# A change to a kernel

A Trainium2 kernel in Tile for eight cores. Each change is traced through the code before it is run; then its result is given, and at the end why.

## The inputs

From the reference program:

~~~python
D_MODEL = 1024
BATCH = 1
SEQ = 256
DEPTH = 1
MIX_WIDTH = D_MODEL
HEAD_DIM = 64
ATTN_WIDTH = MIX_WIDTH // 2
N_ATTN_HEADS = ATTN_WIDTH // HEAD_DIM
CONV_WIDTH = MIX_WIDTH - ATTN_WIDTH
CONV_GROUPS = 8
CONV_KERNEL = 31
MOBA_BLOCK = 256
MOBA_TOPK = 3
Q_CHUNK = 32
N_BUCKETS = 32
MAX_DISTANCE = 1024
FFN_HIDDEN = 2816
FFN_CONV = 3
EPS = 1e-6
NEG = -1e30
kernel_name = "hymba_moba_conformer_convffn_adaln"
_drawn_inputs = setup_float32
def setup_float32(seed: int = 0) -> dict:
    key = jax.random.key(0)
    ks = jax.random.split(key, 20)
    D, F = D_MODEL, FFN_HIDDEN
    n_in = 3 * ATTN_WIDTH + 2 * CONV_WIDTH
    nrm = jax.random.normal
    f32 = jnp.float32
    return {
        "x": nrm(ks[0], (BATCH, SEQ, D), f32),
        "c": nrm(ks[1], (BATCH, D), f32),
        "rel_bias": 0.5 * nrm(ks[2], (N_ATTN_HEADS, N_BUCKETS), f32),
        "ada_w": 0.5 * D ** -0.5 * nrm(ks[3], (DEPTH, D, 6 * D), f32),
        "ada_b": 0.02 * nrm(ks[4], (DEPTH, 6 * D), f32),
        "norm1_g": 1.0 + 0.05 * nrm(ks[5], (DEPTH, D), f32),
        "w_in": D ** -0.5 * nrm(ks[6], (DEPTH, D, n_in), f32),
        "q_norm_g": 1.0 + 0.05 * nrm(ks[7], (DEPTH, HEAD_DIM), f32),
        "k_norm_g": 1.0 + 0.05 * nrm(ks[8], (DEPTH, HEAD_DIM), f32),
        "conv_dw_w": CONV_KERNEL ** -0.5 * nrm(ks[9], (DEPTH, CONV_KERNEL, CONV_WIDTH), f32),
        "conv_dw_b": 0.02 * nrm(ks[10], (DEPTH, CONV_WIDTH), f32),
        "conv_norm_g": 1.0 + 0.05 * nrm(ks[11], (DEPTH, CONV_WIDTH), f32),
        "conv_norm_b": 0.02 * nrm(ks[12], (DEPTH, CONV_WIDTH), f32),
        "w_out": MIX_WIDTH ** -0.5 * nrm(ks[13], (DEPTH, MIX_WIDTH, D), f32),
        "norm2_g": 1.0 + 0.05 * nrm(ks[14], (DEPTH, D), f32),
        "w_up": D ** -0.5 * nrm(ks[15], (DEPTH, D, 2 * F), f32),
        "ffn_dw_w": FFN_CONV ** -0.5 * nrm(ks[16], (DEPTH, FFN_CONV, 2 * F), f32),
        "ffn_dw_b": 0.02 * nrm(ks[17], (DEPTH, 2 * F), f32),
        "w_down": F ** -0.5 * nrm(ks[18], (DEPTH, F, D), f32),
    }
def setup_float32(seed=0):
    import zlib
    import numpy as np
    out = dict(_drawn_inputs(seed))
    spreads = {}
    factors = {'rel_bias': 2.933,
     'ada_b': 2.775,
     'norm1_g': 6.585,
     'q_norm_g': 8.0,
     'k_norm_g': 8.0,
     'conv_dw_b': 8.0,
     'conv_norm_g': 7.189,
     'conv_norm_b': 29.733,
     'norm2_g': 3.757,
     'ffn_dw_b': 8.0}
    for name, (base, spread) in spreads.items():
        noise = np.random.default_rng([zlib.crc32(name.encode()), seed]).standard_normal(out[name].shape)
        drawn = base * np.exp(spread * noise) if base else spread * noise
        out[name] = __import__('jax').numpy.asarray(drawn.astype(out[name].dtype))
    for name, factor in factors.items():
        out[name] = (out[name] * factor).astype(out[name].dtype)
    return out
def setup_inputs():
    return {k: jnp.asarray(v).astype(jnp.bfloat16) for k, v in setup_float32(0).items()}
~~~

## The kernel

This version passes the check below.

~~~python
import numpy as np
import concourse.bass as bass
from concourse import mybir
AF = mybir.ActivationFunctionType
ALU = mybir.AluOpType
AX = mybir.AxisListType
BF = mybir.dt.bfloat16
FH = mybir.dt.float16
F32 = mybir.dt.float32
ALL8 = ("core_a", "core_b", "hbm")
BUCKET_STARTS = [0, 1, 2, 3, 4, 5, 6, 7, 8, 9, 10, 11, 12, 13, 14, 15, 16, 21, 27, 35, 46, 59, 77, 99, 128, 166, 216]
EPS = 1e-6
def input_shard_spec():
    return {
        "c": (None, ALL8),
        "rel_bias": (ALL8, None),
        "ada_w": (None, ALL8, None),
        "conv_dw_w": (None, None, ALL8),
        "conv_dw_b": (None, ALL8),
        "conv_norm_g": (None, ALL8),
        "conv_norm_b": (None, ALL8),
        "w_out": (None, None, ALL8),
        "w_down": (None, ALL8, None),
    }
def _onehot():
    import ml_dtypes
    oh = np.zeros((33, 384), np.float32)
    starts = np.array(BUCKET_STARTS)
    for j in range(384):
        d = j - 127
        oh[int(np.searchsorted(starts, d, side="right")) - 1 if d >= 0 else 32, j] = 1.0
    return oh.astype(ml_dtypes.bfloat16)
def _eye():
    import ml_dtypes
    return np.eye(128, dtype=np.float32).astype(ml_dtypes.bfloat16)
def kernel(tc, ins, outs):
    nc = tc.nc
    out = outs[0]
    V, S, G, T, SP = nc.vector, nc.scalar, nc.gpsimd, nc.tensor, nc.sync
    pid = SP.partition_id()
    oh_dram = nc.inline_tensor(_onehot(), name="t5_onehot")
    rank_dram = nc.inline_tensor(np.repeat(np.eye(8, dtype=np.float32)[:, None, :], 128, axis=1), name="rank_onehot")
    eye_dram = nc.inline_tensor(_eye(), name="eye128")
    ET = mybir.EngineType
    with tc.sbuf_pool(name="sb", bufs=1) as sb, tc.psum_pool(name="ps", bufs=1) as pp, tc.tile_pool(name="dr", bufs=1, space=bass.MemoryType.DRAM) as dr:
        with tc.manual_schedule(engines={ET.PE, ET.Activation, ET.DVE, ET.Pool, ET.SP}):
            body(tc, ins, out, V, S, G, T, SP, pid, sb, pp, dr, oh_dram, rank_dram, eye_dram)
def body(tc, ins, out, V, S, G, T, SP, pid, sb, pp, dr, oh_dram, rank_dram, eye_dram):
    def st(shape, dt, name):
        return sb.tile(shape, dt, name=name)
    def mm(name):
        return pp.tile([128, 512], F32, name=name, tag="mm", bufs=6)
    def sm(name):
        return pp.tile([128, 512], F32, name=name, tag="sm", bufs=2)
    def after(inst, *earlier):
        for e in earlier:
            tc.add_manual_dep(inst.ins, e.ins.name, mybir.DependencyInfo(mybir.DependencyClass.Sync, mybir.DependencyReason.DATA), reason="order")
        return inst
    c_t = st([128, 1], BF, "c_t")
    ada = st([128, 6144], BF, "ada")
    x_t = st([128, 2, 1024], BF, "x_t")
    eyeb = st([128, 128], BF, "eyeb")
    win = st([128, 8, 5, 64], BF, "win")
    stg1 = st([56, 128], BF, "stg1")
    stgA = st([16, 128], BF, "stgA")
    stgB = st([13, 128], BF, "stgB")
    stg3 = st([4, 704], BF, "stg3")
    oh = st([33, 384], BF, "oh")
    relc = st([33, 1], BF, "relc")
    rk = st([128, 8], F32, "rk")
    xo = st([128, 2, 128], BF, "xo")
    wout = st([128, 8, 128], BF, "wout")
    wup = st([128, 8, 2, 352], BF, "wup")
    wdn = st([128, 3, 1024], BF, "wdn")
    m1s = st([128, 16], F32, "m1s")
    m1r = st([128, 8, 16], F32, "m1r")
    m2s = st([128, 32], F32, "m2s")
    m2r = st([128, 8, 32], F32, "m2r")
    ys = st([128, 256], BF, "ys")
    yr = st([128, 8, 256], BF, "yr")
    zs = st([128, 256], BF, "zs")
    zr = st([128, 8, 256], BF, "zr")
    qs = st([128, 2], F32, "qs")
    qr = st([128, 8, 2], F32, "qr")
    CH = ((0, 96), (96, 96), (192, 64))
    PT = ((0, 192), (192, 64))
    hs = [st([128, 8, n], BF, f"hs{i}") for i, (_, n) in enumerate(CH)]
    hr = [st([128, 8, n], BF, f"hr{i}") for i, (_, n) in enumerate(CH)]
    fs = [st([n, 128], BF, f"fs{i}") for i, (_, n) in enumerate(CH)]
    fr = [st([n, 8, 128], BF, f"fr{i}") for i, (_, n) in enumerate(CH)]
    onef = st([128, 256], FH, "onef")
    V.memset(onef[:], 1.0)
    V.memset(relc[32:33, :], -1e30)
    V.memset(stgA[0:1, 0:64], 0.0)
    V.memset(stgB[:], 0.0)
    SP.dma_start(out=ada[:, 0:1024], in_=ins["ada_w"][0, :, 0:1024])
    S.dma_start(out=c_t[:], in_=ins["c"][0].rearrange("(p o) -> p o", o=1))
    S.preload_act_table_set("natural_log_exp_and_others")
    SP.dma_start(out=ada[:, 1024:2048], in_=ins["ada_w"][0, :, 1024:2048])
    S.dma_start(out=x_t[:, 0, :], in_=ins["x"][0, 0:128, :])
    SP.dma_start(out=x_t[:, 1, :], in_=ins["x"][0, 128:256, :])
    wi = ins["w_in"][0].rearrange("(k p) (j n) -> p k j n", p=128, j=5)[:, :, :, bass.ds(pid * 64, 64)]
    S.dma_start(out=eyeb[:], in_=eye_dram[:])
    S.dma_start(out=stg1[0:48, :], in_=ins["ada_b"][0].rearrange("(r f) -> r f", f=128))
    SP.dma_start(out=win[:, :, 2, :], in_=wi[:, :, 1, :])
    G.dma_start(out=stg1[48:56, :], in_=ins["norm1_g"][0].rearrange("(r f) -> r f", f=128))
    G.dma_start(out=oh[:], in_=oh_dram[:])
    G.dma_start(out=relc[0:32, :], in_=ins["rel_bias"][0].rearrange("(p o) -> p o", o=1))
    G.dma_start(out=stgA[0:1, 64:128], in_=ins["conv_dw_w"][0, 0:1, :])
    G.dma_start(out=stgA[1:16, :].rearrange("s (two c) -> s two c", two=2), in_=ins["conv_dw_w"][0, 1:31, :].rearrange("(s two) c -> s two c", two=2))
    fpar = st([128, 6, 4], F32, "fpar")
    mhalf = st([128, 2], F32, "mhalf")
    G.memset(fpar[:], 0.0)
    G.memset(mhalf[:], -0.5)
    o64 = st([128, 64], BF, "o64")
    bd = st([128, 128], BF, "bd")
    oneb = st([128, 128], BF, "oneb")
    ok1 = st([128, 1], BF, "ok1")
    epst = st([128, 1], F32, "epst")
    lnb = st([128, 1], F32, "lnb")
    lsc = st([128, 1], F32, "lsc")
    ainp = st([128, 288], FH, "ainp")
    V.memset(epst[:], EPS)
    V.memset(oneb[:], 1.0)
    V.memset(o64[:], 1.0 / 64)
    V.memset(ok1[:], 1.0 / 1024)
    V.memset(ainp[:, 0:32], 0.0)
    V.memset(bd[:], 0.0)
    V.memset(bd[0:64, 0:64], 1.0 / 64)
    V.memset(lnb[0:64, :], EPS)
    V.memset(lnb[64:128, :], 1.0)
    V.memset(lsc[0:64, :], -0.5)
    V.memset(lsc[64:128, :], -1.0)
    def warm(n, w=256):
        p = mm("warm")
        for _ in range(n):
            T.matmul(p[:, 0:w], lhsT=onef[:, 0:128], rhs=onef[:, 0:w], start=True, stop=True)
    with tc.collective(
        replica_groups=[list(range(8))],
        shared_outs=[m1r[:], m2r[:], yr[:], zr[:], qr[:], *[t[:] for t in hr], *[t[:] for t in fr]],
        sems=14,
    ) as cc:
        sems = cc.sems
        def send(dst, src, i):
            n = cc.remote_dma_broadcast_einops(dst, src, remote_sem=sems[i], repeat="R p f -> S p R f")
            cc.wait_inc(sems[i], n, acquire=[dst])
        ce = st([128, 1], F32, "ce")
        cs = st([128, 1], FH, "cs")
        S.activation(ce[:], c_t[:], AF.Exp, scale=-1.0)
        V.tensor_scalar(out=ce[:], in0=ce[:], scalar1=1.0, scalar2=None, op0=ALU.add)
        V.reciprocal(ce[:], ce[:])
        V.tensor_tensor(out=cs[:], in0=c_t[:], in1=ce[:], op=ALU.mult)
        warm(14)
        psm = sm("psm")
        for i in range(16):
            T.matmul(psm[:, i:i + 1], lhsT=ada[:, i * 128:(i + 1) * 128], rhs=cs[:], start=True, stop=True)
        warm(6)
        m1 = V.tensor_copy(m1s[:], psm[:, 0:16])
        send(m1r[:], m1s[:], 0)
        after(SP.dma_start(out=win[:, :, 3, :], in_=wi[:, :, 4, :]), m1)
        SP.dma_start(out=win[:, :, 0, :], in_=wi[:, :, 0, :])
        SP.dma_start(out=win[:, :, 1, :], in_=wi[:, :, 3, :])
        SP.dma_start(out=win[:, :, 4, :], in_=wi[:, :, 2, :])
        G.dma_start(out=stgB[0:1, 0:64], in_=ins["q_norm_g"][:])
        G.dma_start(out=stgB[1:2, 0:64], in_=ins["k_norm_g"][:])
        G.dma_start(out=stgB[2:3, 64:128], in_=ins["conv_dw_b"][:])
        G.dma_start(out=stgB[3:4, 64:128], in_=ins["conv_norm_g"][:])
        G.dma_start(out=stgB[4:5, 64:128], in_=ins["conv_norm_b"][:])
        ps4 = sm("ps4")
        T.matmul(ps4[:, 0:384], lhsT=relc[:, 0:1].broadcast_to([33, 128]), rhs=oh[:], start=True, stop=True)
        par = st([128, 56], F32, "par")
        hpA = st([128, 16], BF, "hpA")
        cen = st([128, 64], FH, "cen")
        ps1 = sm("ps1")
        T.matmul(ps1[:, 64:80], lhsT=stgA[:], rhs=eyeb[0:16, 0:16], start=True, stop=True)
        T.matmul(ps1[:, 0:56], lhsT=stg1[:], rhs=eyeb[0:56, 0:56], start=True, stop=True)
        warm(10)
        sq = st([128, 2, 512], BF, "sq")
        sv = st([128, 2, 512], BF, "sv")
        ss = st([128, 2, 2], F32, "ss")
        rx = st([128, 2], F32, "rx")
        dgx = st([128, 2, 128], FH, "dgx")
        for a in range(2):
            S.activation(sq[:, a, :], x_t[:, a, 0:512], AF.Square, accum_out=ss[:, 0, a:a + 1])
            V.scalar_tensor_tensor(out=sv[:, a, :], in0=x_t[:, a, 512:1024], scalar=1.0, in1=x_t[:, a, 512:1024], op0=ALU.mult, op1=ALU.mult, accum_out=ss[:, 1, a:a + 1])
        tb = st([128, 384], BF, "tb")
        S.activation(tb[:], ps4[:, 0:384], AF.Copy)
        tdr = dr.tile([128 * 384], BF, name="tdr")
        SP.dma_start(out=tdr[:].rearrange("(p f) -> p f", f=384), in_=tb[:])
        V.tensor_tensor(out=rx[:], in0=ss[:, 0, :], in1=ss[:, 1, :], op=ALU.add)
        V.tensor_copy(par[:], ps1[:, 0:56])
        S.activation(rx[:], rx[:], AF.Ln, scale=1.0 / 1024, bias=epst[:])
        S.activation(rx[:], rx[:], AF.Exp, scale=-0.5)
        mod = st([128, 48], F32, "mod")
        s1 = st([128, 8], F32, "s1")
        V.tensor_reduce(out=mod[:, 0:16], in_=m1r[:].rearrange("p r c -> p c r"), op=ALU.add, axis=AX.X)
        for a in range(2):
            V.tensor_scalar(out=dgx[:, a, :], in0=eyeb[:], scalar1=rx[:, a:a + 1], scalar2=None, op0=ALU.mult)
        V.tensor_tensor(out=mod[:, 0:16], in0=mod[:, 0:16], in1=par[:, 0:16], op=ALU.add)
        V.scalar_tensor_tensor(out=s1[:], in0=mod[:, 8:16], scalar=1.0, in1=par[:, 48:56], op0=ALU.add, op1=ALU.mult)
        V.tensor_copy(hpA[:], ps1[:, 64:80])
        for h in range(2):
            V.tensor_scalar(out=cen[h * 64:(h + 1) * 64, :], in0=eyeb[h * 64:(h + 1) * 64, h * 64:(h + 1) * 64], scalar1=-1.0 / 64, scalar2=None, op0=ALU.add)
        V.tensor_copy(bd[64:128, 64:128], eyeb[64:128, 64:128])
        cw = st([128, 16, 64], FH, "cw")
        G.tensor_tensor(out=cw[:], in0=cen[:].rearrange("p (o b) -> p o b", o=1).broadcast_to([128, 16, 64]), in1=hpA[:].rearrange("p (a o) -> p a o", o=1).broadcast_to([128, 16, 64]), op=ALU.mult)
        pst = [mm(f"pst{g}") for g in range(4)]
        for k in range(8):
            for a in range(2):
                T.matmul(pst[k // 2][:, (k % 2) * 256 + a * 128:(k % 2) * 256 + (a + 1) * 128], lhsT=x_t[:, a, k * 128:(k + 1) * 128], rhs=dgx[:, a, :], start=True, stop=True)
        xn = st([128, 8, 256], FH, "xn")
        for k in range(8):
            src = pst[k // 2][:, (k % 2) * 256:(k % 2 + 1) * 256]
            if k // 2 % 2 == 0:
                V.tensor_scalar(out=xn[:, k, :], in0=src, scalar1=s1[:, k:k + 1], scalar2=mod[:, k:k + 1], op0=ALU.mult, op1=ALU.add)
            else:
                S.activation(xn[:, k, :], src, AF.Identity, scale=s1[:, k:k + 1], bias=mod[:, k:k + 1])
        SP.dma_start(out=ada[:, 2048:4096], in_=ins["ada_w"][0, :, 2048:4096])
        SP.dma_start(out=stgB[5:13, :], in_=ins["norm2_g"][0].rearrange("(r f) -> r f", f=128))
        wo = ins["w_out"][0]
        SP.dma_start(out=wout[0:64, :, :], in_=wo[0:512, :].rearrange("(r p) n -> p r n", p=64))
        SP.dma_start(out=stg3[0:3, :].rearrange("k (j n) -> k j n", j=2), in_=ins["ffn_dw_w"][0].rearrange("k (j n) -> k j n", j=2)[:, :, bass.ds(pid * 352, 352)])
        SP.dma_start(out=stg3[3:4, :].rearrange("k (j n) -> k j n", j=2), in_=ins["ffn_dw_b"][:].rearrange("k (j n) -> k j n", j=2)[:, :, bass.ds(pid * 352, 352)])
        biasT = st([128, 256], BF, "biasT")
        SP.dma_start(out=biasT[:], in_=tdr[127:127 + 128 * 383].rearrange("(p f) -> p f", f=383)[:, 0:256])
        SP.dma_start(out=ada[:, 4096:6144], in_=ins["ada_w"][0, :, 4096:6144])
        SP.dma_start(out=wout[64:128, :, :], in_=wo[512:1024, :].rearrange("(r p) n -> p r n", p=64))
        SP.dma_start(out=rk[:], in_=rank_dram[bass.ds(pid, 1), :, :].rearrange("o p f -> p (o f)"))
        SP.dma_start(out=xo[:], in_=ins["x"][0].rearrange("(a p) d -> p a d", p=128)[:, :, bass.ds(pid * 128, 128)])
        wu = ins["w_up"][0].rearrange("(k p) (j n) -> p k j n", p=128, j=2)[:, :, :, bass.ds(pid * 352, 352)]
        SP.dma_start(out=wup[:, :, 1, :], in_=wu[:, :, 1, :])
        SP.dma_start(out=wup[:, :, 0, :], in_=wu[:, :, 0, :])
        psK, psQ = mm("psK"), mm("psQ")
        def proj(ps, lo, ks):
            for k in ks:
                T.matmul(ps[:, 0:256], lhsT=win[:, k, lo:lo + 2, :].rearrange("p a b -> p (a b)"), rhs=xn[:, k, :], start=(k == 0), stop=(k == 7))
        ke = st([128, 256], BF, "ke")
        rke = st([128, 256], F32, "rke")
        sqq = st([64, 256], BF, "sqq")
        rq = st([64, 256], F32, "rq")
        qk = st([64, 2, 256], FH, "qk")
        e1 = st([128, 256], F32, "e1")
        for k in range(0, 8, 2):
            proj(psK, 2, range(k, k + 2))
            warm(1, 128)
        S.activation(e1[64:128, :], psK[64:128, 0:256], AF.Exp, scale=-1.0)
        S.activation(ke[0:64, :], psK[0:64, 0:256], AF.Square)
        V.tensor_scalar(out=ke[64:128, :], in0=e1[64:128, :], scalar1=1e30, scalar2=None, op0=ALU.min)
        proj(psQ, 0, range(5))
        pmK = sm("pmK")
        T.matmul(pmK[:, 0:256], lhsT=bd[:], rhs=ke[:], start=True, stop=True)
        S.activation(rke[:], pmK[:, 0:256], AF.Ln, bias=lnb[:])
        proj(psQ, 0, range(5, 8))
        S.activation(sqq[:], psQ[0:64, 0:256], AF.Square)
        S.activation(rke[:], rke[:], AF.Exp, scale=lsc[:])
        psm2 = sm("psm2")
        for i in range(16):
            T.matmul(psm2[:, i:i + 1], lhsT=ada[:, 2048 + i * 128:2048 + (i + 1) * 128], rhs=cs[:], start=True, stop=True)
        warm(2)
        pmQ = sm("pmQ")
        T.matmul(pmQ[0:64, 0:256], lhsT=o64[0:64, :], rhs=sqq[:], start=True, stop=True)
        S.activation(rq[:], pmQ[0:64, 0:256], AF.Ln, bias=epst[0:64, :])
        S.activation(rq[:], rq[:], AF.Exp, scale=-0.5)
        hpB = st([128, 13], F32, "hpB")
        ps2 = sm("ps2")
        gq = st([64, 1], F32, "gq")
        cvb = st([128, 1], FH, "cvb")
        cbb = st([128, 1], F32, "cbb")
        T.matmul(ps2[:, 0:13], lhsT=stgB[:], rhs=eyeb[0:13, 0:13], start=True, stop=True)
        V.tensor_copy(m2s[:, 0:16], psm2[:, 0:16])
        V.tensor_tensor(out=ainp[64:128, 30:286], in0=psQ[64:128, 0:256], in1=rke[64:128, :], op=ALU.mult)
        V.tensor_tensor(out=ainp[0:64, 31:287], in0=psQ[64:128, 0:256], in1=rke[64:128, :], op=ALU.mult)
        psV = mm("psV")
        v_t = st([128, 2, 64], BF, "v_t")
        for a in range(2):
            for k in range(8):
                T.matmul(psV[:, a * 64:(a + 1) * 64], lhsT=xn[:, k, a * 128:(a + 1) * 128], rhs=win[:, k, 4, :], start=(k == 0), stop=(k == 7))
        V.tensor_copy(hpB[:], ps2[:, 0:13])
        V.tensor_scalar(out=gq[:], in0=hpB[0:64, 0:1], scalar1=0.125, scalar2=None, op0=ALU.mult)
        V.tensor_copy(cvb[64:128, :], hpB[64:128, 2:3])
        V.scalar_tensor_tensor(out=qk[:, 0, :], in0=psK[0:64, 0:256], scalar=hpB[0:64, 1:2], in1=rke[0:64, :], op0=ALU.mult, op1=ALU.mult)
        V.scalar_tensor_tensor(out=qk[:, 1, :], in0=psQ[0:64, 0:256], scalar=gq[:], in1=rq[:], op0=ALU.mult, op1=ALU.mult)
        MI = (128, 128, 96)
        psf = sm("psf")
        for j in range(2):
            for i in range(3):
                m = MI[i]
                T.matmul(psf[0:m, (j * 3 + i) * 4:(j * 3 + i + 1) * 4], lhsT=stg3[:, j * 352 + i * 128:j * 352 + i * 128 + m], rhs=eyeb[0:4, 0:4], start=True, stop=True)
        for i in range(3):
            S.activation(fpar[0:MI[i], i:6:3, :], psf[0:MI[i], 0:24].rearrange("p (j c) -> p j c", c=4)[:, i:6:3, :], AF.Copy)
        S.activation(v_t[:], psV[:, 0:128].rearrange("p (a b) -> p a b", a=2), AF.Copy)
        fdg = st([128, 6, 3, 128], BF, "fdg")
        for j in (3, 4, 5, 2):
            G.tensor_tensor(out=fdg[:, j, :, :], in0=eyeb[:].rearrange("p (o b) -> p o b", o=1).broadcast_to([128, 3, 128]), in1=fpar[:, j, 0:3].rearrange("p (a o) -> p a o", o=1).broadcast_to([128, 3, 128]), op=ALU.mult)
        for j in (0, 1):
            for k in range(3):
                S.activation(fdg[:, j, k, :], eyeb[:], AF.Copy, scale=fpar[:, j, k:k + 1])
        psS, psT, psC = mm("psS"), mm("psT"), mm("psC")
        T.matmul(psS[:, 0:128], lhsT=biasT[:, 0:128], rhs=eyeb[:], start=True, stop=False)
        T.matmul(psS[:, 128:256], lhsT=biasT[:, 128:256], rhs=eyeb[:], start=False, stop=False)
        T.matmul(psS[:, 256:384], lhsT=biasT[:, 0:128], rhs=eyeb[:], start=False, stop=False)
        T.matmul(psT[:, 0:256], lhsT=eyeb[:], rhs=biasT[:, 0:256], start=True, stop=False)
        T.matmul(psT[:, 256:384], lhsT=eyeb[:], rhs=biasT[:, 0:128], start=False, stop=False)
        def conv(js):
            for j in js:
                T.matmul(psC[64:128, 0:256], lhsT=cw[:, j, :], rhs=ainp[:, 2 * j:2 * j + 256], start=(j == 0), stop=(j == 15))
        conv(range(4))
        T.matmul(ps2[64:128, 16:17], lhsT=cen[64:128, :], rhs=cvb[64:128, :], start=True, stop=True)
        V.tensor_copy(cbb[64:128, :], ps2[64:128, 16:17])
        conv(range(4, 5))
        T.matmul(psS[:, 0:128], lhsT=qk[:, 1, 0:128], rhs=qk[:, 0, 0:128], start=False, stop=False)
        T.matmul(psS[:, 128:384], lhsT=qk[:, 1, 128:256], rhs=qk[:, 0, :], start=False, stop=True)
        conv(range(5, 7))
        T.matmul(psT[:, 0:256], lhsT=qk[:, 0, 0:128], rhs=qk[:, 1, :], start=False, stop=False)
        T.matmul(psT[:, 256:384], lhsT=qk[:, 0, 128:256], rhs=qk[:, 1, 128:256], start=False, stop=False)
        conv(range(7, 14))
        nm = st([128, 2], F32, "nm")
        dn = st([128, 2, 128], BF, "dn")
        V.tensor_reduce(out=nm[:, 0:1], in_=psS[:, 0:128], op=ALU.max, axis=AX.X, negate=True)
        V.tensor_scalar(out=dn[:, 0, :], in0=eyeb[:], scalar1=nm[:, 0:1], scalar2=None, op0=ALU.mult)
        V.tensor_reduce(out=nm[:, 1:2], in_=psS[:, 128:384], op=ALU.max, axis=AX.X, negate=True)
        V.tensor_scalar(out=dn[:, 1, :], in0=eyeb[:], scalar1=nm[:, 1:2], scalar2=None, op0=ALU.mult)
        conv(range(14, 16))
        T.matmul(psT[:, 0:256], lhsT=oneb[:], rhs=dn[:].rearrange("p a b -> p (a b)"), start=False, stop=False)
        T.matmul(psT[:, 256:384], lhsT=oneb[:], rhs=dn[:, 1, :], start=False, stop=True)
        pT = st([128, 384], BF, "pT")
        csq = st([128, 256], BF, "csq")
        crs = st([128, 256], F32, "crs")
        S.activation(csq[64:128, :], psC[64:128, 0:256], AF.Square, bias=cbb[64:128, :])
        S.activation(pT[:], psT[:, 0:384], AF.Exp)
        pv = sm("pv")
        T.matmul(pv[64:128, 0:256], lhsT=o64[64:128, :], rhs=csq[64:128, :], start=True, stop=True)
        psm3 = mm("psm3")
        for i in range(16, 32):
            T.matmul(psm3[:, i - 16:i - 15], lhsT=ada[:, 2048 + i * 128:2048 + (i + 1) * 128], rhs=cs[:], start=True, stop=True)
        psY, psL = mm("psY"), sm("psL")
        T.matmul(psL[:, 0:1], lhsT=pT[:, 0:128], rhs=oneb[:, 0:1], start=True, stop=True)
        T.matmul(psL[:, 1:2], lhsT=pT[:, 128:256], rhs=oneb[:, 0:1], start=True, stop=False)
        T.matmul(psL[:, 1:2], lhsT=pT[:, 256:384], rhs=oneb[:, 0:1], start=False, stop=True)
        T.matmul(psY[0:64, 0:256], lhsT=v_t[:, 0, :], rhs=pT[:, 0:256], start=True, stop=False)
        T.matmul(psY[0:64, 128:256], lhsT=v_t[:, 1, :], rhs=pT[:, 256:384], start=False, stop=True)
        m2c = V.tensor_copy(m2s[:, 16:32], psm3[:, 0:16])
        send(m2r[:], m2s[:], 3)
        after(SP.dma_start(out=wdn[0:96, 2, :], in_=ins["w_down"][0, 256:352, :]), m2c)
        rl = st([128, 2], F32, "rl")
        dl = st([128, 2, 128], FH, "dl")
        V.reciprocal(rl[:], psL[:, 0:2])
        for a in range(2):
            V.tensor_scalar(out=dl[:, a, :], in0=eyeb[:], scalar1=rl[:, a:a + 1], scalar2=None, op0=ALU.mult)
        S.activation(crs[64:128, :], pv[64:128, 0:256], AF.Ln, bias=epst[64:128, :])
        S.activation(crs[64:128, :], crs[64:128, :], AF.Exp, scale=-0.5)
        S.preload_act_table_set("silu_and_others")
        cz = st([128, 256], F32, "cz")
        V.scalar_tensor_tensor(out=cz[64:128, :], in0=psC[64:128, 0:256], scalar=cbb[64:128, :], in1=crs[64:128, :], op0=ALU.add, op1=ALU.mult)
        yu = st([64, 256], F32, "yu")
        V.tensor_copy(yu[:], psY[0:64, 0:256])
        T.matmul(psL[0:64, 256:512], lhsT=onef[:, 0:64], rhs=dl[:].rearrange("p a b -> p (a b)"), start=True, stop=True)
        V.tensor_tensor(out=ys[0:64, :], in0=psL[0:64, 256:512], in1=yu[:], op=ALU.mult)
        send(yr[0:64, :, :], ys[0:64, :], 1)
        silu = S.activation(ys[64:128, :], cz[64:128, :], AF.Silu, scale=hpB[64:128, 3:4], bias=hpB[64:128, 4:5])
        send(yr[64:128, :, :], ys[64:128, :], 2)
        warm(8)
        psx = sm("psx")
        for a in range(2):
            T.matmul(psx[:, 128 + a * 128:128 + (a + 1) * 128], lhsT=xo[:, a, :], rhs=eyeb[:], start=True, stop=True)
        after(SP.dma_start(out=wdn[:, 0:2, :], in_=ins["w_down"][0, 0:256, :].rearrange("(k p) n -> p k n", p=128)), silu)
        V.tensor_reduce(out=mod[:, 16:48], in_=m2r[:].rearrange("p r c -> p c r"), op=ALU.add, axis=AX.X)
        V.tensor_tensor(out=mod[:, 16:48], in0=mod[:, 16:48], in1=par[:, 16:48], op=ALU.add)
        sh2 = st([128, 8], FH, "sh2")
        V.tensor_copy(sh2[:], mod[:, 24:32])
        V.scalar_tensor_tensor(out=mod[:, 32:40], in0=mod[:, 32:40], scalar=1.0, in1=hpB[:, 5:13], op0=ALU.add, op1=ALU.mult)
        gsel = st([128, 4, 8], F32, "gsel")
        gown = st([128, 4], F32, "gown")
        gs = st([128, 1], F32, "gs")
        V.tensor_tensor(out=gsel[:], in0=mod[:, 16:48].rearrange("p (a b) -> p a b", a=4), in1=rk[:].rearrange("p (o b) -> p o b", o=1).broadcast_to([128, 4, 8]), op=ALU.mult)
        V.tensor_reduce(out=gown[:], in_=gsel[:], op=ALU.add, axis=AX.X)
        V.tensor_tensor(out=gs[:], in0=gown[:, 0:1], in1=gown[:, 2:3], op=ALU.mult)
        xoT = st([128, 256], F32, "xoT")
        S.activation(xoT[:], psx[:, 128:384], AF.Copy)
        xs = st([128, 256], F32, "xs")
        V.tensor_scalar(out=xs[:], in0=xoT[:], scalar1=gown[:, 2:3], scalar2=None, op0=ALU.mult)
        dg2 = st([128, 128], FH, "dg2")
        V.tensor_scalar(out=dg2[:], in0=eyeb[:], scalar1=gown[:, 3:4], scalar2=None, op0=ALU.mult)
        psB = sm("psB")
        nB = st([128, 6], F32, "nB")
        V.memset(nB[:], 0.0)
        def shift(j):
            for i in range(3):
                m = MI[i]
                for k in range(8):
                    T.matmul(psB[0:m, j * 3 + i:j * 3 + i + 1], lhsT=wup[:, k, j, i * 128:i * 128 + m], rhs=sh2[:, k:k + 1], start=(k == 0), stop=(k == 7))
        warm(5)
        shift(0)
        warm(3)
        psO = mm("psO")
        for r in range(8):
            T.matmul(psO[:, 0:256], lhsT=wout[:, r, :], rhs=yr[:, r, :], start=(r == 0), stop=(r == 7))
        x2f = st([128, 256], F32, "x2f")
        def zsend(c):
            lo, n = CH[c]
            tok = slice(lo, lo + n)
            V.scalar_tensor_tensor(out=zs[:, tok], in0=psO[:, tok], scalar=gs[:], in1=xs[:, tok], op0=ALU.mult, op1=ALU.add)
            send(zr[:, :, tok], zs[:, tok], (4, 10, 13)[c])
        zsend(0)
        zsend(1)
        V.scalar_tensor_tensor(out=x2f[:], in0=psO[:, 0:256], scalar=gown[:, 0:1], in1=xoT[:], op0=ALU.mult, op1=ALU.add)
        zsend(2)
        x2h = st([128, 256], FH, "x2h")
        sq2 = st([128, 256], BF, "sq2")
        S.activation(sq2[:], x2f[:], AF.Square)
        V.tensor_copy(x2h[:], x2f[:])
        shift(1)
        warm(7)
        psr = sm("psr")
        for a in range(2):
            T.matmul(psr[:, a:a + 1], lhsT=sq2[:, a * 128:(a + 1) * 128], rhs=ok1[:], start=True, stop=True)
        V.tensor_scalar(out=qs[:], in0=psr[:, 0:2], scalar1=EPS / 8, scalar2=None, op0=ALU.add)
        send(qr[:], qs[:], 5)
        for i in range(3):
            V.tensor_scalar(out=nB[0:MI[i], i:6:3], in0=psB[0:MI[i], i:6:3], scalar1=-1.0, scalar2=None, op0=ALU.mult)
        hb = st([128, 6, 258], BF, "hb")
        for h in range(2):
            V.tensor_copy(hb[:, :, h], nB[:])
        wsum = st([128, 6], F32, "wsum")
        bp = st([128, 6], F32, "bp")
        V.tensor_reduce(out=wsum[:], in_=fpar[:, :, 0:3], op=ALU.add, axis=AX.X)
        V.tensor_tensor(out=bp[:], in0=wsum[:], in1=nB[:], op=ALU.mult)
        V.tensor_tensor(out=bp[:], in0=fpar[:, :, 3], in1=bp[:], op=ALU.subtract)
        r2 = st([128, 2], F32, "r2")
        dr2 = st([128, 2, 128], FH, "dr2")
        V.tensor_reduce(out=r2[:], in_=qr[:].rearrange("p r c -> p c r"), op=ALU.add, axis=AX.X)
        G.tensor_tensor(out=r2[:], in0=r2[:], in1=mhalf[:], op=ALU.pow)
        for a in range(2):
            V.tensor_scalar(out=dr2[:, a, :], in0=eyeb[:], scalar1=r2[:, a:a + 1], scalar2=None, op0=ALU.mult)
        rbc = st([128, 256], F32, "rbc")
        hid = [[st([128, PT[a][1]], BF, f"hid{a}{i}") for i in range(3)] for a in range(2)]
        sg = [[st([128, PT[a][1]], BF, f"sg{a}{i}") for i in range(3)] for a in range(2)]
        psU, pd = {}, {}
        G3, U3 = [(1, i) for i in range(3)], [(0, i) for i in range(3)]
        order = [U3[0], G3[0], U3[1], G3[1], U3[2], G3[2]]
        ut = [[st([128, PT[a][1]], F32, f"ut{a}{i}") for i in range(3)] for a in range(2)]
        def up(a, j, i, lo=None, n=None):
            m = MI[i]
            if (a, j, i) not in psU:
                psU[a, j, i] = mm(f"pu{a}{j}{i}")
            if lo is None:
                lo, n = PT[a]
            o = lo - PT[a][0]
            for k in range(8):
                T.matmul(psU[a, j, i][0:m, o:o + n], lhsT=wup[:, k, j, i * 128:i * 128 + m], rhs=zr[:, k, lo:lo + n], start=(k == 0), stop=(k == 7))
        def scale(a, j, i):
            m, jj = MI[i], j * 3 + i
            lo, n = PT[a]
            V.tensor_tensor(out=hb[0:m, jj, 2 + lo:2 + lo + n], in0=psU[a, j, i][0:m, 0:n], in1=rbc[0:m, lo:lo + n], op=ALU.mult)
        def conv3(a, j, i):
            m, jj = MI[i], j * 3 + i
            lo, n = PT[a]
            pc = (mm, sm)[j](f"pc{a}{jj}")
            for k in range(3):
                T.matmul(pc[0:m, 0:n], lhsT=fdg[0:m, jj, k, 0:m], rhs=hb[0:m, jj, k + lo:k + lo + n], start=(k == 0), stop=(k == 2))
            if j == 1:
                S.activation(sg[a][i][0:m, :], pc[0:m, 0:n], AF.Silu, bias=bp[0:m, jj:jj + 1])
            else:
                V.scalar_tensor_tensor(out=hid[a][i][0:m, :], in0=pc[0:m, 0:n], scalar=bp[0:m, jj:jj + 1], in1=sg[a][i][0:m, :], op0=ALU.add, op1=ALU.mult)
        def tapu(a, i):
            m = MI[i]
            lo, n = PT[a]
            S.activation(ut[a][i][0:m, :], hb[0:m, i, 2 + lo:2 + lo + n], AF.Identity, scale=fpar[0:m, i, 2:3], bias=bp[0:m, i:i + 1])
        def convu(a, i):
            m = MI[i]
            lo, n = PT[a]
            for k in (1, 0):
                V.scalar_tensor_tensor(out=ut[a][i][0:m, :], in0=hb[0:m, i, k + lo:k + lo + n], scalar=fpar[0:m, i, k:k + 1], in1=ut[a][i][0:m, :], op0=ALU.mult, op1=ALU.add)
        def gate(a, i):
            m = MI[i]
            V.tensor_tensor(out=hid[a][i][0:m, :], in0=ut[a][i][0:m, :], in1=sg[a][i][0:m, :], op=ALU.mult)
        def down(c, i):
            m = MI[i]
            lo, n = CH[c]
            a = c // 2
            lo -= PT[a][0]
            for hf in range(2):
                if i == 0:
                    pd[c, hf] = (mm, mm, sm)[c](f"pd{c}{hf}")
                for s in range(4):
                    d = hf * 512 + s * 128
                    T.matmul(pd[c, hf][:, s * n:(s + 1) * n], lhsT=wdn[0:m, i, d:d + 128], rhs=hid[a][i][0:m, lo:lo + n], start=(i == 0 and s == 0), stop=(i == 2 and s == 3))
        def ship(c):
            n = CH[c][1]
            for hf in range(2):
                dst = hs[c][:, hf * 4:(hf + 1) * 4, :].rearrange("p s f -> p (s f)")
                if c == 0 or hf == c - 1:
                    S.activation(dst, pd[c, hf][:, 0:4 * n], AF.Copy)
                else:
                    V.tensor_copy(dst, pd[c, hf][:, 0:4 * n])
            n = cc.remote_dma_broadcast_einops(hr[c][:], hs[c][:], remote_sem=sems[(6, 7, 11)[c]], rearrange="R P S F -> S P R F")
            cc.wait_inc(sems[(6, 7, 11)[c]], n, acquire=[hr[c][:]])
        for j, i in order[:2]:
            up(0, j, i, *CH[0])
        for j, i in order[:2]:
            up(0, j, i, *CH[1])
        for j, i in order[2:4]:
            up(0, j, i)
        pq = sm("pq")
        T.matmul(pq[:, 0:256], lhsT=onef[:, 0:128], rhs=dr2[:].rearrange("p a b -> p (a b)"), start=True, stop=True)
        S.activation(rbc[:], pq[:, 0:256], AF.Copy)
        for j, i in order[4:]:
            up(0, j, i)
        g, u = G3, U3
        def tail_u(a, i):
            if (a, i) in DVE_TAPS:
                convu(a, i)
                gate(a, i)
            else:
                conv3(a, 0, i)
        def head_u(a, i):
            if (a, i) in DVE_TAPS:
                tapu(a, i)
        DVE_TAPS = ()
        plan = (
            (scale, 0, *u[0]), (head_u, 0, 0), (scale, 0, *g[0]), (scale, 0, *u[1]), (head_u, 0, 1), (scale, 0, *g[1]), (scale, 0, *u[2]), (head_u, 0, 2), (scale, 0, *g[2]),
            (conv3, 0, *g[0]), (tail_u, 0, 0), (up, 1, *u[0]), (scale, 1, *u[0]), (conv3, 0, *g[1]), (tail_u, 0, 1), (up, 1, *g[0]), (scale, 1, *g[0]),
            (conv3, 0, *g[2]), (tail_u, 0, 2), (up, 1, *u[1]), (up, 1, *g[1]), (up, 1, *u[2]), (up, 1, *g[2]),
            (scale, 1, *u[1]), (scale, 1, *g[1]), (scale, 1, *u[2]), (scale, 1, *g[2]),
            (down, 0, 0), (down, 0, 1), (down, 0, 2), (ship, 0),
            (conv3, 1, *g[0]), (tail_u, 1, 0), (conv3, 1, *g[1]), (tail_u, 1, 1), (down, 1, 0), (down, 1, 1),
            (conv3, 1, *g[2]), (tail_u, 1, 2), (down, 1, 2), (ship, 1),
            (down, 2, 0), (down, 2, 1), (down, 2, 2), (ship, 2),
        )
        for f, *args in plan:
            f(*args)
        for c, (lo, n) in enumerate(CH):
            pf = mm(f"pf{c}")
            T.matmul(pf[0:n, 0:128], lhsT=x2h[:, lo:lo + n], rhs=eyeb[:], start=True, stop=False)
            for r in range(8):
                T.matmul(pf[0:n, 0:128], lhsT=hr[c][:, r, :], rhs=dg2[:], start=False, stop=(r == 7))
            last = V.tensor_copy(fs[c][:], pf[0:n, 0:128])
            send(fr[c][:], fs[c][:], (8, 9, 12)[c])
        for a, (lo, n) in enumerate(CH):
            after(SP.dma_start(out=out[0, lo:lo + n, :], in_=fr[a][:].rearrange("p r f -> p (r f)")), last)
~~~

## The check

Each version is built for the chip and then run in the instruction-level simulator with its race detector on. The run must end, and the outputs must be finite and agree with the reference within bounds. A version can fail by a data race, a semaphore race, a deadlock, NaN or inf, wrong values, a read of memory that it has not written, or a refusal by the build. The simulator fills memory that was never written with NaN and refuses most reads of bytes that still belong to an earlier tile. Tile gives a tile its slot at its first write; tiles of one tag take their slots in the order in which the code first writes them, while other ready work may be reordered; a deadlock over slots is found when the kernel is built.

## Change 1, to the kernel above

~~~diff
--- before.py
+++ after.py
@@ -516,7 +516,7 @@
         def head_u(a, i):
             if (a, i) in DVE_TAPS:
                 tapu(a, i)
-        DVE_TAPS = ()
+        DVE_TAPS = ((0,0),(0,1),(0,2),(1,0))
         plan = (
             (scale, 0, *u[0]), (head_u, 0, 0), (scale, 0, *g[0]), (scale, 0, *u[1]), (head_u, 0, 1), (scale, 0, *g[1]), (scale, 0, *u[2]), (head_u, 0, 2), (scale, 0, *g[2]),
             (conv3, 0, *g[0]), (tail_u, 0, 0), (up, 1, *u[0]), (scale, 1, *u[0]), (conv3, 0, *g[1]), (tail_u, 0, 1), (up, 1, *g[0]), (scale, 1, *g[0]),
~~~

### Trace

1. The diff has one hunk: `DVE_TAPS = ()` becomes four pairs, (0,0), (0,1), (0,2), (1,0). It touches the `ut` tiles, `hid`, `hb`, `fpar`, `bp`, `sg`, and through a skipped `conv3(a, 0, i)` the PSUM tiles `pc00`, `pc01`, `pc02`, `pc10` of tag `mm`. No semaphore or shape changes.

2. Name binding. `head_u` and `tail_u` read `DVE_TAPS` when called, and the tuple is bound before the loop over `plan`. `(a, i) in DVE_TAPS` compares tuples of ints. Closed.

3. Trips for a = 0. `(scale, 0, *u[0])` writes `hb[0:128, 0, 2:194]`; then `head_u(0,0)` runs `tapu`, ACT Identity over `hb[.., 2:194]` with `scale=fpar[0:m, i, 2:3]`, `bias=bp[0:m, i:i+1]`, both F32 [m,1], writing all 192 columns of `ut[0][0]`. The Trainium skill says cheap functions such as copy and identity are in every table set, so the silu set can stay loaded. `head_u(0,1)` and `head_u(0,2)` follow the same way, i=2 with m = 96.

4. Are the taps right? `convu` adds k=1 on `hb[.., 1:193]` and k=0 on `hb[.., 0:192]`. Columns 0 and 1 are written by `V.tensor_copy(hb[:, :, h], nB[:])`. The sum is tap 2 + tap 1 + tap 0 + `bp`, which is what `conv3` computes with `fdg` and adds `bp` to. `gate` multiplies by `sg[0][i]`, written by `conv3(0, *g[i])` just before each tail. Values for a = 0 agree; only rounding differs.

5. Operand legality. `convu` has in0 BF16 SBUF, in1 F32 SBUF, a F32 pointer scalar, all starting at partition 0, so both inputs share a quadrant. Its output equals in1 with identical step, so the overlap is exact. Closed.

6. Could slots deadlock? Six `mm` slots take `pu000`, `pu010`, `pu001`, `pu011`, `pu002`, `pu012`. The next six are `pu100`, `pu110`, `pu101`, `pu111`, `pu102`, `pu112`, with no `pc` between them. Each waits on a `scale(0, ..)`, and all six of those precede the tails in the DVE queue. DVE then waits in `gate(0,0)` on `sg` from ACT, which waits on PE's `conv3(0,1,0)`; that one uses tag `sm` and stands before `up(1, ..)` on PE. `pd00` reuses `pu100`'s slot after `scale(1, *u[0])`, which stands on DVE after `tail_u(0,0)`. No cycle appears.

7. Overlap in `hb`: `scale(1, ..)` writes from column 194; the a=0 taps read up to 193. Disjoint.

8. Space: newly used `ut` tiles are 3·768 + 256 = 2560 bytes per partition. The big tiles (`ada` 12 KiB, `wup` 11 KiB, `wdn` 6 KiB and the rest) come to about half of the roughly 208 KiB usable. Closed.

9. Trip for (1,0). `plan` has `(tail_u, 1, 0)` after `(conv3, 1, *g[0])`. Since (1,0) is in `DVE_TAPS`, it runs `convu(1,0)` and `gate(1,0)`. Who wrote `ut[1][0]` first? Only `tapu` gives a `ut` tile its initial value, and it is reached only through `head_u`. The `head_u` entries are `(head_u, 0, 0)`, `(head_u, 0, 1)`, `(head_u, 0, 2)`; none has a = 1. So `tapu(1,0)` is never called.

10. The first access to `ut[1][0]` is therefore `convu`, k=1: `out=ut[a][i][0:m, :]` with `in1=ut[a][i][0:m, :]`. It reads 128 × 64 F32 values that no instruction wrote. No memset touches `ut`, and its name is its own tag with one buffer, so no earlier contents are intended there. The bytes are the simulator's NaN fill. If let through, NaN would pass by `gate` to `hid[1][0]`, `down(1,0)`, `down(2,0)` and the outputs for tokens 192 to 255 and, since `lo = 96 - 0` for c=1 uses `hid[0]`, not into chunk 1.

11. Correction to step 10: `a = c // 2`, so `down(1,0)` uses a=0 and only `down(2, ..)` consumes `hid[1][0]`. The finding stands.

12. Remaining places: `tail_u(1,1)` and `tail_u(1,2)` are not in `DVE_TAPS` and run `conv3` as before.

13. Weighing: the a=0 taps hold. The one fault is the accumulate into `ut[1][0]` with no `tapu`, certain on every schedule. The unwritten read comes ahead of any NaN in an output, so a refusal of that read is forecast, with NaN on the way as the neighbouring outcome.

Verdict before the run: it reads memory that it has not written, or goes out of bounds (chance of passing: 2 in 100).

### Result

The version read memory that it had not written, or went out of bounds.

~~~text
concourse.bass_interp.WorkerFailure: Worker process crashed during simulation: 1 (exit code 1), 2 (exit code 1), 3 (exit code 1), 4 (exit code 1), 5 (exit code 1), 6 (exit code 1), 7 (exit code 1), 8 (exit code 1)
Worker 1 raised RuntimeError: Attempt to read data for sbuf tensor ut10_709 (id: 124) accessed memory that's uninitialized
(The other workers' errors are in this exception's `raised`, and on stderr.)
~~~

## Trying a fix

Steps 9 and 10 already found this fault: the message's sbuf tensor `ut10_709` is `ut[1][0]`, read by `convu(1, 0)`. A repair has to supply `(head_u, 1, 0)` after `(scale, 1, *u[0])` and before `(tail_u, 1, 0)`, which keeps all four pairs.

~~~diff
--- before.py
+++ after.py
@@ -524,5 +524,5 @@
             (scale, 1, *u[1]), (scale, 1, *g[1]), (scale, 1, *u[2]), (scale, 1, *g[2]),
             (down, 0, 0), (down, 0, 1), (down, 0, 2), (ship, 0),
-            (conv3, 1, *g[0]), (tail_u, 1, 0), (conv3, 1, *g[1]), (tail_u, 1, 1), (down, 1, 0), (down, 1, 1),
+            (head_u, 1, 0), (conv3, 1, *g[0]), (tail_u, 1, 0), (conv3, 1, *g[1]), (tail_u, 1, 1), (down, 1, 0), (down, 1, 1),
             (conv3, 1, *g[2]), (tail_u, 1, 2), (down, 1, 2), (ship, 1),
             (down, 2, 0), (down, 2, 1), (down, 2, 2), (ship, 2),
~~~

`tapu(1, 0)` fills all 64 columns of `ut[1][0]` from `hb` columns 194 to 257, which `scale(1, 0, 0)` wrote earlier. On ACT it stands behind `ship(0)`, whose PSUM inputs need only earlier gates, so `convu(1, 0)` waits in no cycle. No tile or semaphore is added. The remaining risk is a fault in the a=0 taps that the crash hid, or a rounding difference beyond the bounds; both look small. Chance of passing: 93 in 100.

The patched version passed the check.

The run confirms that `(head_u, 1, 0)` supplies the missing write and that all four pairs run within the bounds; nothing was run on a chip. It cures the fault and gives up no part of the change. `tapu(1, 0)` stands behind the copies of `ship(0)` on ACT; directly after `(scale, 1, *u[0])` would also do. The forecast's "need only earlier gates" is false: `pd00` and `pd01` also need `wdn` loads and slots freed by `scale(1, ..)`.

## Why change 1 failed

The deciding rule, that a tile must be written before it is read, comes from the check; the missing writer comes from the code. In the kernel before the change, `DVE_TAPS = ()` sent every u part to `conv3`, so `ut` was never touched.

A chip would be harmed (not run): `convu` would add to whatever bytes lay there, and the tap 2 term and `bp` would be absent. `gate` then fills `hid[1][0]`, which `down(2, 0)` carries into tokens 192 to 255.

The trace in hindsight. Steps 9 and 10 decided it, by the right cause. Step 10 holds a false statement: it sent NaN through "`down(1,0)`, `down(2,0)`"; with `a = c // 2`, `down(1, 0)` reads `hid[0][0]`. Step 11 corrects it. The 2560 bytes of step 8 recount (3 · 768 + 256). The result settles the doubt of step 13: the read is refused before NaN spreads. The run reached the simulator, so the build had already refused neither the operands of step 5 nor the slots of step 6. The values of step 4 stayed open, since the run stopped; the patched version runs all three a = 0 taps and (1,0), and passed. The trace named no second fault, and none showed.

To carry over. When a change widens a selection tuple that turns on an accumulate path, check for each added pair that the separately listed step giving the accumulator its first value is also scheduled for that pair, ahead of the first accumulate.
